# Hybrid attention and gated-recurrence block with a 32-expert top-4 mixture

A Trainium2 kernel in Tile, and a series of changes to it. Each change is traced through the code, then its result is given.

The kernel normalises 256 tokens and 16 meta tokens, projects them with weights split into `hi` and `lo` parts, runs attention and recurrent heads, and mixes the result back into `h`. A router picks four of 32 experts per token, and the experts are processed in 15 `UNITS` with 32, 64 or 128 slots per expert, with one-hot matmuls gathering rows into `XT` and spreading results back. Weight chunks of 16 KiB per partition stream through `ring` and the `rings` pools, and the eight PSUM banks are shared by the tags `pj` (2), `g` (2) and `s` (4). The last two units add straight into four `total` banks, and a loop under `tc.If(anyv > 0)` handles experts with more tokens than their capacity. Recorded tile accesses order the engines, and a slot passes on once every access of its tile is done.

## The inputs

The reference program's inputs, by name, type and shape:

~~~text
x: float32 [1, 256, 1024]
meta_tokens: float32 [16, 1024]
ln_emb_g: float32 [1024]
ln_emb_b: float32 [1024]
w_in: float32 [1, 1024, 3584]
lambda_q1: float32 [1, 64]
lambda_k1: float32 [1, 64]
lambda_q2: float32 [1, 64]
lambda_k2: float32 [1, 64]
subln_g: float32 [1, 128]
hgrn_lb_table: float32 [2, 512]
hgrn_norm_g: float32 [1, 128]
w_out: float32 [1, 1024, 1024]
ln1_g: float32 [1, 1024]
ln1_b: float32 [1, 1024]
w_router: float32 [1, 1024, 32]
b_router: float32 [1, 32]
w_gate_up: float32 [1, 32, 1024, 2048]
b_gate_up: float32 [1, 32, 2048]
w_down: float32 [1, 32, 1024, 1024]
b_down: float32 [1, 32, 1024]
ln2_g: float32 [1, 1024]
ln2_b: float32 [1, 1024]
~~~

## The kernel

This version passes the check below. Parts that the changes do not touch are left out, as marked.

~~~python
import math
from contextlib import ExitStack
import numpy as np
import concourse.bacc as bacc
import concourse.bass as bass
import concourse.tile as tile
from concourse import mybir
from concourse.bass_utils import run_bass_kernel_spmd
F32 = mybir.dt.float32
F32R = mybir.dt.float32r
I32 = mybir.dt.int32
U32 = mybir.dt.uint32
AF = mybir.ActivationFunctionType
OP = mybir.AluOpType
PSUM = mybir.MemoryType.PSUM if hasattr(mybir, "MemoryType") else bass.MemoryType.PSUM
P = 128
D = 1024
T = 256
NM = 16
L = T + NM
NE = 32
SL = 64
KT = D // P
ALPHA = 2.0 ** 0.25
LAM0 = 0.8 - 0.6 * math.exp(0.0)
EPS = 1e-5
RING, RAW, SPL, T1, T4 = 6, 4, 3, 9, 4
PIECES = ([j for m in range(4) for j in (16 + m, 12 + m)] + [20, 21, 22, 23, 24, 25, 26, 27]
          + [j for m in range(4) for j in (m, 4 + m)] + [8, 9, 10, 11])
HEADS = [4, 5, 6, 7, 0, 1, 2, 3]
C_ID, C_TRI, C_ONE, C_IOTA, C_IOTA1 = 0, 128, 256, 384, 416
C_KC = C_IOTA1 + P
C_KR, C_GRP, C_SEL = C_KC + 2, C_KC + 2 + NE, C_KC + 4 + NE
C_CAP = C_SEL + 2 * 2
NC_CONST = C_CAP + NE
E_ROT, E_COS = 0, 128
E_SIN, E_MSK = E_COS + L, E_COS + 2 * L
NC_MIX = E_MSK + 5 * 64
V_EG, V_EB, V_SUB, V_HN, V_LB, V_LAM, V_G1, V_B1 = 0, 8, 16, 17, 18, 26, 30, 38
NC_VEC, NC_VEC0 = 46, 16
STEPS = """
both 0, pad 0
# ... lines 43 to 73 left out
NS = 2
UNITS = [(64, (0, 1)), (32, (28, 29, 30, 31)), (128, (2,)), (64, (18, 19)), (64, (16, 17)), (64, (14, 15)), (64, (12, 13)),
         (64, (5,)), (64, (10, 11)), (128, (3,)), (64, (8, 9)), (32, (24, 25, 26, 27)), (128, (4,)),
         (32, (20, 21, 22, 23)), (64, (6, 7))]
def constants():
# ... lines 79 to 82 left out
    c[:, C_ONE:C_ONE + P] = 1.0
    c[:, C_IOTA:C_IOTA + NE] = np.arange(NE)
    c[:, C_IOTA1:C_IOTA1 + P] = np.arange(1, P + 1)
    e = np.arange(NE)
    key = np.where(e < NS, 1e6 - e, NE - 1 - e)
    c[:, C_KC] = key[i % NE]
    c[:, C_KC + 1] = 6 * (i % NE)
    c[:, C_KR:C_KR + NE] = key
    for j in range(2):
        c[:, C_GRP + j] = i // NE % 2 == j
        for r in range(NS):
            c[:, C_SEL + j * NS + r] = (i // NE % 2 == j) & (i % NE == r)
    for w, unit in UNITS:
        c[:, C_CAP + np.array(unit)] = w
    x = np.zeros((P, NC_MIX), np.float32)
    rot = np.zeros((P, P), np.float32)
    for m in range(2):
        for j in range(32):
            rot[m * 64 + j, m * 64 + 32 + j] = -1.0
            rot[m * 64 + 32 + j, m * 64 + j] = 1.0
    x[:, E_ROT:E_ROT + P] = rot.T
    pos = np.arange(L, dtype=np.float32)
    inv = (1.0 / (np.float32(10000.0) ** (np.arange(0, 64, 2, dtype=np.float32) / np.float32(64)))).astype(np.float32)
    ang = (pos[:, None] * inv[None, :]).astype(np.float32)
    ang = np.concatenate([ang, ang, ang, ang], axis=1).T
    x[:, E_COS:E_COS + L] = np.cos(ang)
    x[:, E_SIN:E_SIN + L] = np.sin(ang)
    for lv, m in enumerate((1, 2, 4, 8, 16)):
        tt = np.arange(P).reshape(-1, 2, m)[:, 1].reshape(-1)
        x[:, E_MSK + lv * 64:E_MSK + lv * 64 + 64] = (
            (i[:, None] // (2 * m) == tt[None, :] // (2 * m)) & ((i[:, None] // m) % 2 == 0))
    return c, x
def build(ctx, tc, x, meta, consts_d, mixc_d, vecs_d, rows_d, win_d, wout_d, wr_d, br_d, bgu_d, bdn_d, wexp_d, out):
    nc = tc.nc
    cpool = ctx.enter_context(tc.tile_pool(name="cpool", bufs=1))
    small = ctx.enter_context(tc.tile_pool(name="small", bufs=2))
    ps = ctx.enter_context(tc.tile_pool(name="ps", bufs=2, space=bass.MemoryType.PSUM))
# ... lines 120 to 122 left out
    wpool = wst.enter_context(tc.tile_pool(name="wpool", bufs=1, side="right"))
    rawst = ExitStack()
    pool = rawst.enter_context(tc.tile_pool(name="pro", bufs=1, side="right"))
    ring = ctx.enter_context(tc.tile_pool(name="ring", bufs=RING))
    def slot(name):
        return ring.tile([P, 4096], F32, name=name, tag="w")
    c4, c1, c2, c3 = (slot("c%d" % i) for i in range(4))
    def bank(tag):
        return ps.tile([P, 512], F32, name="ps_" + tag, tag=tag, bufs=4 if tag == "s" else 2)
    def t1(name, shape=(P, L), dt=F32):
        return cpool.tile(list(shape), dt, name=name, tag="t1", bufs=T1)
    def t4(name, shape=(P, D), dt=F32):
        return cpool.tile(list(shape), dt, name=name, tag="t4", bufs=T4)
    h = cpool.tile([P, 2, D], F32, name="h")
    con = cpool.tile([P, NC_CONST], F32, name="con")
    vec = cpool.tile([P, NC_VEC], F32, name="vec")
    mixc = pool.tile([P, NC_MIX], F32, name="mixc")
# ... lines 140 to 142 left out
    def fetch(i):
        t = pool.tile([P, 1024], F32, name="wraw", tag="raw", bufs=RAW)
        nc.sync.dma_start(t, win_d[i] if i < 28 else wout_d[i - 28])
        wraw[i] = t
    parts = {}
    def split(i):
        raw = wraw.pop(i)
        hi = wpool.tile([P, 1024], F32R, name="whi", tag="hi", bufs=SPL)
        lo = wpool.tile([P, 1024], F32R, name="wlo", tag="lo", bufs=SPL)
        nc.scalar.copy(hi, raw)
        nc.vector.tensor_tensor(lo, raw, hi.bitcast(F32), op=OP.subtract)
        parts[i] = (hi, lo)
        if i + RAW < 36:
            fetch(i + RAW)
    epst = cpool.tile([P, 1], F32, name="epst")
    nc.vector.memset(epst, EPS)
    warm = small.tile([P, 1], F32, name="warm", bufs=1)
# ... lines 160 to 170 left out
    wr = cpool.tile([P, KT, NE], F32, name="wr")
    br = cpool.tile([1, NE], F32, name="br")
    brb = cpool.tile([P, NE], F32, name="brb")
    bgu = cpool.tile([P, 2, 512], F32R, name="bgu")
# ... lines 175 to 177 left out
    def row_bcast(r, name):
        t = pool.tile([P, D], F32, name=name, tag="raw", bufs=RAW)
        nc.sync.dma_start(t, bass.AP(tensor=rows_d.tensor, offset=rows_d.offset + r * D, ap=[[0, P], [1, D]]))
        return t
    def ln_stats(src, n, nm):
        st = small.tile([P, 2, 6], F32, name="st_" + nm, tag="st", bufs=3)
        for c in range(2):
            nc.vector.bn_stats(st[:n, c, :], src[:, c * 512:(c + 1) * 512])
        mv = small.tile([P, 2], F32, name="mv_" + nm, tag="mv", bufs=3)
        nc.vector.bn_aggr(mv[:n], st[:n])
        sd = small.tile([P, 1], F32, name="sd_" + nm, tag="sd", bufs=3)
        nc.scalar.activation(sd[:n], mv[:n, 1:2], AF.Sqrt, bias=epst[:n], scale=1.0)
        rs = small.tile([P, 1], F32, name="rs_" + nm, tag="rs", bufs=3)
# ... lines 191 to 193 left out
    hL7 = pool.tile([P, L], F32R, name="hL7")
# ... lines 195 to 197 left out
    tb = [bank(t) for t in ("pj", "pj", "g", "g", "s", "s", "s", "s")]
    def keep_busy(dst, n):
        for _ in range(n):
            nc.tensor.matmul(dst, ident, ident, start=True, stop=True)
    keep_busy(tb[7][:, 384:512], 9)
    for src, n, c0, more in ((hm[:, :], NM, 0, 2), (h[:, 0, :], P, NM, 5), (h[:, 1, :], P, NM + P, 4)):
        mu, rs = ln_stats(src, n, "e")
        if c0 > NM:
            nmr = small.tile([P, 1], F32, name="nmr")
# ... lines 207 to 220 left out
    lb = cpool.tile([P, 4], F32, name="lb")
    olb = cpool.tile([P, 4], F32, name="olb")
    nlam = cpool.tile([P, 1], F32, name="nlam")
    sub8 = cpool.tile([P, 1], F32, name="sub8")
    def bounds():
        nc.sync.dma_start(vec[:, NC_VEC0:], vecs_d[:, NC_VEC0:])
        lbd = small.tile([P, 4], F32, name="lbd", bufs=1)
        nc.vector.tensor_tensor(lbd, vec[:, V_LB:V_LB + 4], vec[:, V_LB + 4:V_LB + 8], op=OP.subtract)
        nc.scalar.activation(lb, lbd, AF.Sigmoid)
        nc.vector.tensor_scalar(olb, lb, -1.0, 1.0, op0=OP.mult, op1=OP.add)
        nc.vector.tensor_scalar(sub8, vec[:, V_SUB:V_SUB + 1], 1.0 - LAM0, None, op0=OP.mult)
    def lam():
        lp = small.tile([64, 2], F32, name="lp", bufs=1)
        nc.vector.tensor_tensor(lp, vec[0:64, V_LAM:V_LAM + 2], vec[0:64, V_LAM + 2:V_LAM + 4], op=OP.mult)
        b = bank("g")
        nc.tensor.matmul(b[:, 0:2], ones[0:64, :], lp, start=True, stop=True)
        le = small.tile([P, 2], F32, name="le", bufs=1)
        nc.scalar.activation(le, b[:, 0:2], AF.Exp)
        nc.vector.scalar_tensor_tensor(nlam, le[:, 1:2], -LAM0, le[:, 0:1], op0=OP.add, op1=OP.subtract)
    def router_fold(half):
        b = bank("g")
        if half == 0:
# ... lines 243 to 249 left out
            nc.vector.tensor_tensor(bgu[64:P], braw[64:P], bgu[64:P].bitcast(F32), op=OP.subtract)
            nc.vector.tensor_tensor(br, b[0:1, 0:NE], br, op=OP.add)
            nc.vector.tensor_tensor(wr, wr, vec[:, V_G1:V_G1 + 8][:, :, None].to_broadcast([P, KT, NE]), op=OP.mult)
            return
        nc.tensor.matmul(b[:, 0:NE], ones[0:1, :], br, start=True, stop=True)
        nc.tensor.matmul(b[:, P:P + KT * NE], ones, wr.rearrange("p k e -> p (k e)"), start=True, stop=True)
        nc.vector.tensor_copy(brb, b[:, 0:NE])
        sm = t1("wsum", (P, NE))
        nc.vector.tensor_reduce(sm, b[:, P:P + KT * NE].rearrange("p (k e) -> p e k", k=KT), axis=mybir.AxisListType.X,
                                op=OP.add)
        nc.vector.scalar_tensor_tensor(wr, sm[:, None, :].to_broadcast([P, KT, NE]), -1.0 / D, wr, op0=OP.mult, op1=OP.add)
    def residual():
        eg, eb = row_bcast(0, "eg"), row_bcast(1, "eb")
        for a in range(2):
            nc.vector.tensor_tensor(h[:, a, :], h[:, a, :], eg, op=OP.mult)
            nc.vector.tensor_tensor(h[:, a, :], h[:, a, :], eb, op=OP.add)
    rc, rings = [0], []
    def chunk(src, parts=1):
        i = rc[0]
        rc[0] += 1
        j = i if i < RING + 4 else (i - RING - 4) % (RING + 3)
        if i == RING + 1:
            t = cpool.tile([P, 4096], F32, name="wchunk", tag="yacc")
        elif j < RING:
            t = ring.tile([P, 4096], F32, name="wchunk", tag="w")
        else:
            t = rings[0 if j == RING else 1].tile([P, 4096], F32, name="wchunk", tag="w")
        for j in range(parts):
            js = slice(j * 4096 // parts, (j + 1) * 4096 // parts)
            nc.sync.dma_start(t[:, js], src[:, js])
        return t
    def project(i, n, post):
        whi, wlo = parts.pop(i)
        b = bank("pj")
        for k in range(KT):
            ks = slice(k * P, (k + 1) * P)
            for j, (w, v) in enumerate(((whi, hH[:, k]), (whi, hL[k]), (wlo, hH[:, k]))):
                nc.tensor.matmul(b[:, 0:n], w[:, ks], v[:, L - n:L], start=(k == 0 and j == 0),
                                 stop=(k == KT - 1 and j == 2))
        post(b[:, 0:n])
    def both(i):
# ... lines 291 to 301 left out
    def part(c, o, n, rows=P):
        return c[0:rows, o:o + n]
# ... lines 304 to 306 left out
    Tns = [part(c3, 3584, 512), pool.tile([P, 256], F32, name="Tn1")]
    Tmns = [pool.tile([P, 32], F32, name="Tmn%d" % i) for i in range(2)]
    Tm = pool.tile([P, 4, NM], F32, name="Tm")
    Km = pool.tile([P, 4, NM], F32, name="Km")
# ... lines 311 to 313 left out
    vmt = pool.tile([P, 512], F32, name="vm")
# ... lines 315 to 324 left out
    def pad(i):
        if i == 0:
            nc.gpsimd.memset(part(c4, 1024, 1024), 0.0)
            nc.gpsimd.memset(vmt, 0.0)
        else:
            nc.gpsimd.memset(part(c3, 3424, 512), 0.0)
    def take(bufs, key):
        turn[key] = turn.get(key, -1) + 1
        return bufs[turn[key] % len(bufs)]
    yHL = cpool.tile([P, 2, 8, T], F32R, name="yHL", tag="yacc")
# ... lines 335 to 346 left out
    def post_q(m):
        def post(b):
            s = t1("sgq")
            nc.scalar.activation(s[:, 0:T], b, AF.Sigmoid)
            nc.vector.scalar_tensor_tensor(Qx[:, m, :], b, float(P) ** -0.5, s[:, 0:T], op0=OP.mult, op1=OP.mult)
        return post
    def post_g(m):
        def post(b):
            s = t1("sgg")
            nc.scalar.activation(s[:, 0:T], b, AF.Sigmoid)
            nc.vector.tensor_tensor(sg[:, m, :], b, s[:, 0:T], op=OP.mult)
        return post
# ... lines 359 to 415 left out
    def hg_meta():
        for c in range(2):
            b = bank("s")
            for j in range(2):
                nc.tensor.matmul(b[0:NM, j * T:(j + 1) * T], Km[:, 2 * c + j, :], Qx[:, 2 * c + j, :],
                                 start=True, stop=True)
            nc.scalar.copy(ATm[0:NM, 2 * c:2 * c + 2, :].rearrange("p h t -> p (h t)"), b[0:NM])
    def post_v(nm, m):
        def post(b):
            s = take(vts, "vt")
            nc.scalar.copy(s, b)
            vals[nm, m] = s
        return post
    def v_turn(nm, m):
        vx, vm = vals[nm]
        s = vals.pop((nm, m))
        c = bank("g")
        nc.tensor.transpose(c[0:NM, 0:P], s[:, 0:NM], ident)
        for a in range(2):
            nc.tensor.transpose(c[:, P + a * P:2 * P + a * P], s[:, NM + a * P:NM + (a + 1) * P], ident)
        nc.vector.tensor_copy(vm[0:NM, m * P:(m + 1) * P], c[0:NM, 0:P])
        nc.vector.tensor_copy(vx[:, :, m * P:(m + 1) * P], c[:, P:3 * P].rearrange("p (a t) -> p a t", a=2))
    rp = {}
    def post_r(key, n):
        def post(b):
            s = take(rss, "rs")
            nc.scalar.copy(s[:, 0:n], b)
            rp[key] = s
        return post
    def rope(key, dst, m, n):
        s = rp.pop(key)
        c = bank("g")
        nc.tensor.matmul(c[:, 0:n], mixc[:, E_ROT:E_ROT + P], s[:, 0:n], start=True, stop=True)
        t = t1("rt")
        nc.vector.tensor_tensor(t[:, 0:n], c[:, 0:n], mixc[:, E_SIN + L - n:E_SIN + L], op=OP.mult)
        nc.vector.tensor_tensor(s[:, 0:n], s[:, 0:n], mixc[:, E_COS + L - n:E_COS + L], op=OP.mult)
        nc.vector.tensor_tensor(dst[:, m, :], s[:, 0:n], t[:, 0:n], op=OP.add)
    os = {}
    def square(row, o):
        ss = small.tile([P, 2], F32, name="ss", bufs=3)
        for a in range(2):
            sq = t1("sq")
            nc.scalar.activation(sq[:, 0:P], o[:, a, :], AF.Square, accum_out=ss[:, a:a + 1])
        os[row] = (o, ss)
    def fin(row):
        o, ss = os.pop(row)
        nc.scalar.activation(ss, ss, AF.Sqrt, bias=epst, scale=1.0 / P)
        nc.vector.reciprocal(ss, ss)
        yt = t1("yt")[:, 0:T].rearrange("p (a v) -> p a v", a=2)
        nc.vector.tensor_tensor(yt, o, ss[:, :, None].to_broadcast([P, 2, P]), op=OP.mult)
        c = bank("g")[:, 0:T]
        for a in range(2):
# ... lines 468 to 478 left out
    def scores(hh, a):
# ... lines 480 to 484 left out
        mx = small.tile([P, 2], F32, name="mx", bufs=3)
# ... lines 486 to 490 left out
        z = small.tile([P, 2], F32, name="z", bufs=3)
# ... lines 492 to 511 left out
    def token_major(row, terms):
        o = bank("s")[:, 0:T].rearrange("p (a v) -> p a v", a=2)
        for a in range(2):
            for j, (w, v) in enumerate(terms[a]):
                nc.tensor.matmul(o[:, a, :], w, v, start=(j == 0), stop=(j == len(terms[a]) - 1))
        square(row, o)
    def out_a(hh):
        aTm, aT0 = aT.pop(hh)
        va, vam = vals["a"]
        hs = slice(hh * P, (hh + 1) * P)
        token_major(hh, [[(aTm[:, 0:P], vam[:, hs]), (aT0[:, 0:P], va[:, 0, hs])],
                         [(aTm[:, P:T], vam[:, hs]), (aT0[:, P:T], va[:, 0, hs]), (aT0[:, T:T + P], va[:, 1, hs])]])
    def out_b(hh):
        vb, vbm = vals["b"]
        hs = slice(hh * P, (hh + 1) * P)
        token_major(4 + hh, [[(ATm[:, hh, 0:P], vbm[:, hs]), (ATd[:, hh, 0, :], vb[:, 0, hs])],
                             [(ATm[:, hh, P:T], vbm[:, hs]), (ATx[:, hh, :], vb[:, 0, hs]),
                              (ATd[:, hh, 1, :], vb[:, 1, hs])]])
# ... lines 530 to 538 left out
    def prefetch(n):
        for _ in range(n):
            pre.append(chunk(wexp_d[len(pre)]))
    def begin(a):
        mix.append([bank("s" if a else "pj") for _ in range(2)])
    def mixin(a, n):
        k = HEADS[n]
        whi, wlo = parts[28 + n]
        for c in range(2):
            cs = slice(c * 512, (c + 1) * 512)
            for j in range(3):
                y = (yL if j == 1 else yH)[:, k]
                nc.tensor.matmul(mix[a][c], y[:, a * P:(a + 1) * P], (wlo if j == 2 else whi)[:, cs],
                                 start=(n == 0 and j == 0), stop=(n == KT - 1 and j == 2))
    def close():
        rawst.close()
        rings.append(ctx.enter_context(tc.tile_pool(name="ring2", bufs=1)))
# ... lines 556 to 565 left out
    rings.append(ctx.enter_context(tc.tile_pool(name="ring3", bufs=2, side="right")))
    prefetch(3)
    msk = cpool.tile([P, 2, NE], F32, name="msk")
    gat = cpool.tile([P, 2, NE], F32, name="gat")
    psm = cpool.tile([P, 2, NE], F32, name="psm")
    hTs, mus = {}, {}
    def total1(a):
        ha = h[:, a, :]
        for c in range(2):
            cs = slice(c * 512, (c + 1) * 512)
            nc.vector.scalar_tensor_tensor(ha[:, cs], ha[:, cs], ALPHA, mix[a][c], op0=OP.mult, op1=OP.add)
        mus[a] = ln_stats(ha, P, "l1")
    def turn1(a):
        hTs[a] = t4("h1T", (P, KT, P))
        for c in range(2):
            b = bank("s")
            for k in range(4):
                nc.tensor.transpose(b[:, k * P:(k + 1) * P], h[:, a, (c * 4 + k) * P:(c * 4 + k + 1) * P], ident)
            (nc.vector.tensor_copy if a and c else nc.scalar.copy)(hTs[a][:, c * 4:c * 4 + 4, :],
                                                                   b.rearrange("p (k t) -> p k t", t=P))
    lg = bank("g").rearrange("p (a q e) -> p a q e", a=2, q=8)
    def logits(a, ks):
        for k in ks:
            nc.tensor.matmul(lg[:, a, 0:4, :], hTs[a][:, k, :], wr[:, k, None, :].to_broadcast([P, 4, NE]),
                             start=(k == 0), stop=(k == KT - 1))
    ls = small.tile([P, 2, NE], F32, name="lgs", bufs=1)
    m8 = small.tile([P, 2, 8], F32, name="m8", bufs=1)
    def choose(a):
        nc.vector.scalar_tensor_tensor(ls[:, a, :], lg[:, a, 0, :], mus[a][1], brb, op0=OP.mult, op1=OP.add)
        i8 = small.tile([P, 8], U32, name="i8")
        nc.vector.max(m8[:, a, :], ls[:, a, :])
        nc.vector.max_index(i8, m8[:, a, :], ls[:, a, :])
        f8 = small.tile([P, 8], F32, name="f8")
        nc.vector.tensor_copy(f8, i8)
        eq = small.tile([P, 4, NE], F32, name="eq", bufs=1)
# ... lines 601 to 604 left out
    def position(a):
        nc.tensor.matmul(cn[:, a, :], con[:, C_TRI:C_TRI + P], msk[:, a, :], start=True, stop=(a == 0))
        if a:
            nc.tensor.matmul(cn[:, a, :], ones, msk[:, 0, :], start=False, stop=True)
        nc.vector.scalar_tensor_tensor(psm[:, a, :], cn[:, a, :], 1.0, msk[:, a, :], op0=OP.add, op1=OP.mult)
    def normal(a):
        mu, rs = mus[a]
        nmr = small.tile([P, 1], F32, name="nmr")
        nc.vector.scalar_tensor_tensor(nmr, mu, -1.0, rs, op0=OP.mult, op1=OP.mult)
        nc.scalar.activation(h[:, a, :], h[:, a, :], AF.Identity, bias=nmr, scale=rs)
    def weigh(a):
        nm = small.tile([P, 1], F32, name="nm")
        nc.vector.tensor_scalar(nm, m8[:, a, 0:1], -1.0, None, op0=OP.mult)
        ex = small.tile([P, NE], F32, name="ex")
        nc.scalar.activation(ex, ls[:, a, :], AF.Exp, bias=nm, scale=1.0)
        e4 = small.tile([P, 4], F32, name="e4")
        zz = small.tile([P, 1], F32, name="zz")
# ... lines 622 to 624 left out
    def hot(pc, n, w):
        G = t1("G", (P, 2, n, w))
        nc.vector.tensor_tensor(G, con[:, None, None, C_IOTA1:C_IOTA1 + w].to_broadcast([P, 2, n, w]),
                                pc[:, :, :, None].to_broadcast([P, 2, n, w]), op=OP.is_equal)
        return G
    def hot1(G, pc, n, a):
        w = P // n
        nc.vector.tensor_tensor(G[:, a], con[:, None, C_IOTA1:C_IOTA1 + w].to_broadcast([P, n, w]),
                                pc[:, a, :][:, :, None].to_broadcast([P, n, w]), op=OP.is_equal)
    def gather(G, amid=None):
        XT = t4("XT", (P, KT, P))
        ns = G.shape[2] * G.shape[3]
        bs = [bank("s") for _ in range(2)]
        for a in range(2):
            for k in range(KT):
                if amid and (a, k) == (0, 6):
                    amid()
                nc.tensor.matmul(bs[k // 4][:, k % 4 * P:k % 4 * P + ns], h[:, a, k * P:(k + 1) * P],
                                 G[:, a].rearrange("p n w -> p (n w)"), start=(a == 0 and k % 4 == 0),
                                 stop=(a == 1 and k % 4 == 3))
        for k in range(KT):
            src, gk, bk = bs[k // 4][:, k % 4 * P:k % 4 * P + ns], vec[:, V_G1 + k:V_G1 + k + 1], vec[:, V_B1 + k:V_B1 + k + 1]
            if k >= 4:
                nc.vector.tensor_scalar(XT[:, k, 0:ns], src, gk, bk, op0=OP.mult, op1=OP.add)
            else:
                nc.scalar.activation(XT[:, k, 0:ns], src, AF.Identity, bias=bk, scale=gk)
        return XT
    def gated(G, gc):
        Gg = t1("Gg", G.shape)
        nc.vector.tensor_tensor(Gg, G, gc[:, :, :, None].to_broadcast(G.shape), op=OP.mult)
        return Gg
    def turned(Gg):
        cb = bank("g")
        ns = Gg.shape[2] * Gg.shape[3]
        for a in range(2):
            nc.tensor.transpose(cb[0:ns, a * P:(a + 1) * P], Gg[:, a].rearrange("p n w -> p (n w)"), ident)
        C = t1("C", (P, 2, P))
        nc.vector.tensor_copy(C[0:ns], cb[0:ns, 0:T].rearrange("p (a t) -> p a t", a=2))
        return C[0:ns]
# ... lines 664 to 673 left out
    def act_turn(up):
        tr = bank("g")
        for c in range(2):
            nc.tensor.transpose(tr[:, c * P:(c + 1) * P], up[:, c * P:(c + 1) * P], ident)
        at = t1("at", (P, 2, P))
        nc.vector.tensor_copy(at, tr[:, 0:256].rearrange("p (c s) -> p c s", c=2))
        return at
    def bias_of(src, w):
        t = t1("sel", (P, 256), F32R)
        k = 6 if w == 32 else 2
        src = src[:, 2:4] if k == 2 and src.shape[1] == 6 else src
        nc.gpsimd.tensor_copy(t[:, 0:k * w].rearrange("p (j w) -> p j w", j=k), src.to_broadcast([P, k, w]))
        return t[:, 0:k * w]
    def expert64(X, Y, u, w, sel, amid=()):
        def then(p):
            for q, f in amid:
                if p == q:
                    f()
        def gate_up(pp, half=None):
            gu = bank("pj")
            nc.tensor.matmul(gu, sel, bgu[:, pp], start=True, stop=False)
            for kh in range(2):
                wv = w(pp * 2 + kh).rearrange("p (k c) -> p k c", k=4)
                for k in range(4):
                    for ab in range(2):
                        nc.tensor.matmul(gu[ab * 64:(ab + 1) * 64, :], X[:, kh * 4 + k, u * SL:(u + 1) * SL],
                                         wv[:, k, ab * 512:(ab + 1) * 512], start=False, stop=(kh == 1 and k == 3))
                if half and kh == 0:
                    half()
                then(pp * 2 + kh)
            return swiglu(gu)
        def down(c):
            wv = w(4 + c).rearrange("p (f c) -> p f c", f=KT)
            for f in range(KT):
                if len(aTs) == f // 4:
                    aTs.append(act_turn(ups[1]))
                for ab in range(2):
                    nc.tensor.matmul(dn[c][ab * 64:(ab + 1) * 64, 0:256],
                                     aTs[f // 4][:, f % 2, f // 2 % 2 * 64:f // 2 % 2 * 64 + 64],
                                     wv[:, f, ab * 256:(ab + 1) * 256], start=(f == 0), stop=(f == KT - 1))
                if c == 1 and f == 1:
                    then(6)
            for ab in range(2):
                nc.scalar.copy(
                    Y[u * 64:(u + 1) * 64, c * 512 + ab * 256:c * 512 + (ab + 1) * 256],
                    dn[c][ab * 64:(ab + 1) * 64, 0:256])
        ups = [gate_up(0)]
        aTs = []
        ups.append(gate_up(1, lambda: aTs.append(act_turn(ups[0]))))
        then(4)
        if any(p == 4 for p, _ in amid):
            aTs.append(act_turn(ups[1]))
        dn = [bank("pj") for _ in range(2)]
        down(0)
        then(5)
        down(1)
    def expert128(X, Y, w, sel, amid=()):
        def then(p):
            for q, f in amid:
                if p == q:
                    f()
        def gate_up(pp):
            gus = [bank("s" if pp else "pj") for _ in range(2)]
            for ab in range(2):
                nc.tensor.matmul(gus[ab], sel[:, ab * P:(ab + 1) * P], bgu[:, pp], start=True, stop=False)
            for kh in range(2):
                wv = w(pp * 2 + kh).rearrange("p (k c) -> p k c", k=4)
                for ab in range(2):
                    for k in range(4):
                        nc.tensor.matmul(gus[ab], X[:, kh * 4 + k, :], wv[:, k, ab * 512:(ab + 1) * 512],
                                         start=False, stop=(kh == 1 and k == 3))
                then(pp * 2 + kh)
            return [swiglu(g) for g in gus]
        def down(c):
            wv = w(4 + c).rearrange("p (f c) -> p f c", f=KT)
            for f in range(KT):
                nc.tensor.matmul(dn[c], aT[f // 2][:, f % 2, :], wv[:, f, :], start=(f == 0), stop=(f == KT - 1))
            (nc.vector.tensor_copy if c else nc.scalar.copy)(Y[:, c * 512:(c + 1) * 512], dn[c])
        ups = gate_up(0)
        ups += gate_up(1)
        aT = [act_turn(v) for v in ups[0:2]]
        then(4)
        aT += [act_turn(v) for v in ups[2:4]]
        dn = [bank("pj") for _ in range(2)]
        down(0)
        then(5)
        down(1)
    def expert32(X, Y, u, w, sel, amid=()):
        def then(p):
            for q, f in amid:
                if p == q:
                    f()
        us = slice(u * 32, (u + 1) * 32)
        gu = bank("pj")
        for pp in range(2):
            nc.tensor.matmul(gu, sel[:, 64 - 64 * pp:192 - 64 * pp], bgu[:, pp], start=(pp == 0), stop=False)
        for kh in range(2):
            wv = [w(pp * 2 + kh).rearrange("p (k c) -> p k c", k=4) for pp in range(2)]
            for k in range(4):
                for q in range(4):
                    nc.tensor.matmul(gu[q * 32:(q + 1) * 32, :], X[:, kh * 4 + k, us],
                                     wv[q // 2][:, k, q % 2 * 512:(q % 2 + 1) * 512], start=False,
                                     stop=(kh == 1 and k == 3))
            then(kh * 2)
            then(kh * 2 + 1)
        up = swiglu(gu)
        then(4)
        at = act_turn(up)
        dn = bank("pj")
        wv = [w(4 + c).rearrange("p (f c) -> p f c", f=KT) for c in range(2)]
        for f in range(KT):
            for q in range(4):
                nc.tensor.matmul(dn[q * 32:(q + 1) * 32, 0:256], at[:, f % 2, f // 2 * 32:(f // 2 + 1) * 32],
                                 wv[q // 2][:, f, q % 2 * 256:(q % 2 + 1) * 256], start=(f == 0), stop=(f == KT - 1))
            if f == 3:
                then(5)
        for q in range(4):
            nc.scalar.copy(Y[us, q * 256:(q + 1) * 256], dn[q * 32:(q + 1) * 32, 0:256])
    def spread(q):
        row = late["both"][:, 2 + q, :]
        for c in range(2):
            b = bank("s")
            nc.tensor.matmul(b, ones[0:1, :], row[0:1, c * 512:(c + 1) * 512], start=True, stop=True)
            nc.scalar.copy(row[:, c * 512:(c + 1) * 512], b)
    def combine(C, Y):
        acc = late["both"]
        for a in range(2):
            for c in range(2):
                cs = slice(c * 512, (c + 1) * 512)
                o = bank("s")
                nc.tensor.matmul(o, C[:, a, :], Y[0:C.shape[0], cs], start=True, stop=True)
                nc.vector.tensor_tensor(acc[:, a, cs], acc[:, a, cs], o, op=OP.add)
    def dynamic(e6, parts=1):
        return lambda i: chunk(wexp_d[bass.ds(e6 + i, 1)].rearrange("a p c -> p (a c)"), parts if i > 2 else 1)
    def weights(r, parts=1):
        if r < NS:
            return lambda i: pre[r * 6 + i] if r * 6 + i < len(pre) else chunk(wexp_d[r * 6 + i])
        return dynamic(nc.sync.value_load(ordi[0:1, r:r + 1], min_val=0, max_val=(NE - 1) * 6), parts)
    perm = small.tile([P, NE], F32, name="perm", bufs=1)
    cc = small.tile([P, 1], F32, name="cc", bufs=1)
    ordi = cpool.tile([1, 65], I32, name="ordi")
    sels = cpool.tile([P, 6, NE], F32, name="sels")
    psms = cpool.tile([P, 2, NE], F32, name="psms")
    gats = cpool.tile([P, 2, NE], F32, name="gats")
    def ranks():
        b = bank("g")
        for a in range(2):
            for q in range(4):
                nc.tensor.matmul(b[q * NE:(q + 1) * NE, 0:1], msk[:, a, :], ones[:, 0:1], start=(a == 0), stop=(a == 1))
        for a in range(2):
            nc.tensor.matmul(b[:, NE:2 * NE], ones, msk[:, a, :], start=(a == 0), stop=(a == 1))
        nc.vector.tensor_copy(cc, b[:, 0:1])
        kc = small.tile([P, 1], F32, name="kc", bufs=1)
        nc.vector.scalar_tensor_tensor(kc, cc, float(NE), con[:, C_KC:C_KC + 1], op0=OP.mult, op1=OP.add)
        kr = small.tile([P, NE], F32, name="kr", bufs=1)
        nc.vector.scalar_tensor_tensor(kr, b[:, NE:2 * NE], float(NE), con[:, C_KR:C_KR + NE], op0=OP.mult, op1=OP.add)
        rk = small.tile([P, 1], F32, name="rk", bufs=1)
        nc.vector.tensor_scalar(kr, kr, kc, 0.0, op0=OP.is_gt, op1=OP.add, accum_out=rk)
        nc.vector.tensor_scalar(perm, con[:, C_IOTA:C_IOTA + NE], rk, None, op0=OP.is_equal)
    def places():
        b = bank("g")
        nc.tensor.matmul(b[0:1, 0:NE], con[0:NE, C_KC + 1:C_KC + 2], perm[0:NE, :], start=True, stop=True)
        nc.tensor.matmul(b[0:1, NE:2 * NE], cc[0:NE, :], perm[0:NE, :], start=True, stop=True)
        ordf = small.tile([1, 65], F32, name="ordf", bufs=1)
        nc.vector.tensor_copy(ordf[:, 0:NE], b[0:1, 0:NE])
        nc.vector.tensor_tensor(ordf[:, NE:2 * NE], b[0:1, NE:2 * NE], con[0:1, C_CAP:C_CAP + NE], op=OP.is_gt)
        nc.vector.tensor_reduce(ordf[:, 64:65], ordf[:, NE:2 * NE], axis=mybir.AxisListType.X, op=OP.max)
        nc.vector.tensor_copy(ordi, ordf)
# ... lines 842 to 852 left out
    def places_turn():
        late["pT"] = pT = t1("pT", (NE, 2, P))
        for a in range(2):
            b = bank("g")
            nc.tensor.transpose(b[0:NE, 0:P], psm[:, a, :], ident)
            nc.scalar.copy(pT[:, a, :], b[0:NE, 0:P])
# ... lines 859 to 869 left out
    def load_rows():
        late["both"] = acc = cpool.tile([P, 4, D], F32, name="acc", tag="yacc")
        for q in range(2):
            nc.scalar.dma_start(acc[0:1, 2 + q, :], rows_d[4 + q:5 + q, :])
        nc.scalar.dma_start(acc[0:1, 0, :], rows_d[2:3, :])
# ... lines 875 to 899 left out
    G = t1("G", (P, 2, 2, SL))
# ... lines 901 to 904 left out
    XT = gather(G, lambda: (position(1), hot1(G, psm[:, :, 0:2], 2, 1)))
    total, Cs, Ys, Gs = {}, {}, {}, {}
    coming = {0: XT}
    def span(i):
        return slice(UNITS[i][1][0], UNITS[i][1][-1] + 1)
    def one_hots(i):
        Gs[i] = hot(psms[:, :, span(i)], len(UNITS[i][1]), UNITS[i][0])
        coming[i] = gather(Gs[i])
    def slot_gates(i):
        Cs[i] = turned(gated(Gs[i], gats[:, :, span(i)]))
    def weigh_first():
        for a in range(2):
            weigh(a)
        Gs[0] = gated(G, gat[:, :, 0:2])
    def turn_first():
        gates_turn()
        Cs[0] = turned(Gs[0])
    def begin_total():
        for a in range(2):
            total[a] = [bank("s") for _ in range(2)]
            for c in range(2):
                nc.tensor.matmul(total[a][c], ident, late["both"][:, a, c * 512:(c + 1) * 512], start=True, stop=False)
    def add_total(i, c):
        for a in range(2):
            nc.tensor.matmul(total[a][c], Cs[i][:, a, :], Ys[i][:, c * 512:(c + 1) * 512], start=False, stop=(i == end))
    chosen = {}
    def choose_bias(i, r):
        src = con[:, C_SEL:C_SEL + 2 * NS].rearrange("p (j r) -> p j r", j=2) if r < NS else sels
        chosen[r] = bias_of(src[:, :, r:r + 1], UNITS[i][0])
    line = [(i, r) for i, (_, unit) in enumerate(UNITS) for r in unit]
    choose_bias(*line.pop(0))
    end = len(UNITS) - 1
    for i, (w, unit) in enumerate(UNITS):
        XT = coming.pop(i)
        Ys[i] = t4("Y")
        for u, r in enumerate(unit):
            amid = []
            if u == 0 and i and i < end:
                amid.append((4, lambda: combine(Cs.pop(i - 1), Ys.pop(i - 1))))
            if u == 0 and i == end:
                amid += [(c, lambda c=c: add_total(end - 1, c)) for c in range(2)]
            if u and i == end:
                amid.append((6, lambda: add_total(end, 0)))
            if i in (end - 2, end - 1) and u == len(unit) - 1:
                amid.append((3, lambda: spread(i - end + 2)))
            if i == 0:
                amid += [(0, ranks), (0, weigh_first), (1, places), (2, turn_first), (2, places_turn), (3, sort)] if u == 0 else []
            if i == 0 and u == 1:
                amid.append((3, load_rows))
            if i == 1 and u == 0:
                amid.insert(0, (2, begin_acc))
            if u == len(unit) - 1 and i == end - 1:
                amid += [(1, lambda: one_hots(end)), (4, begin_total), (5, lambda: slot_gates(end))]
            elif u == len(unit) - 1 and i < end:
                amid += [(4, lambda: one_hots(i + 1)), (5, lambda: slot_gates(i + 1))]
            sel = chosen.pop(r)
            if line:
                j, q = line.pop(0)
                choose_bias(j, q)
            if w == 32:
                expert32(XT, Ys[i], u, weights(r), sel, amid)
            elif w == 64:
                expert64(XT, Ys[i], u, weights(r, 4 if i == end and u else 1), sel, amid)
            else:
                expert128(XT, Ys[i], weights(r), sel, amid)
    add_total(end, 1)
    ov = out.rearrange("(a p) d -> p a d", p=P)
    acc = late["both"]
    def finish(src):
        g2, b2 = acc[:, 2, :], acc[:, 3, :]
        st = small.tile([P, 2, 2, 6], F32, name="st_l2", bufs=1)
        mv = small.tile([P, 2, 2], F32, name="mv_l2", bufs=1)
        rs = small.tile([P, 2], F32, name="rs_l2", bufs=1)
        nmr = small.tile([P, 2], F32, name="nmr_l2", bufs=1)
        for c in range(2):
            for a in range(2):
                nc.vector.bn_stats(st[:, a, c, :], src(a, c))
                if c:
                    nc.vector.bn_aggr(mv[:, a, :], st[:, a])
                    nc.scalar.activation(rs[:, a:a + 1], mv[:, a, 1:2], AF.Sqrt, bias=epst, scale=1.0)
        res = [t4("res") for _ in range(2)]
        for a in range(2):
            nc.vector.reciprocal(rs[:, a:a + 1], rs[:, a:a + 1])
            nc.vector.scalar_tensor_tensor(nmr[:, a:a + 1], mv[:, a, 0:1], -1.0, rs[:, a:a + 1], op0=OP.mult, op1=OP.mult)
        for a in range(2):
            nc.scalar.activation(res[a][:, 0:512], src(a, 0), AF.Identity, bias=nmr[:, a:a + 1], scale=rs[:, a:a + 1])
        for a in range(2):
            f0, f1 = res[a][:, 0:512], res[a][:, 512:1024]
            nc.vector.scalar_tensor_tensor(f1, src(a, 1), mv[:, a, 0:1], g2[:, 512:1024], op0=OP.subtract, op1=OP.mult)
            nc.vector.scalar_tensor_tensor(f1, f1, rs[:, a:a + 1], b2[:, 512:1024], op0=OP.mult, op1=OP.add)
            eng = nc.vector if a else nc.gpsimd
            eng.tensor_tensor(f0, f0, g2[:, 0:512], op=OP.mult)
            eng.tensor_tensor(f0, f0, b2[:, 0:512], op=OP.add)
            for c, f in ((0, f0), (1, f1)):
                (nc.scalar if c else nc.sync).dma_start(ov[:, a, c * 512:(c + 1) * 512], f)
    finish(lambda a, c: total[a][c])
    for a in range(2):
        for c in range(2):
            nc.scalar.copy(acc[:, a, c * 512:(c + 1) * 512], total[a][c])
    order.close()
    anyv = nc.values_load(ordi[0:1, 64:65], min_val=0, max_val=1)
    with tc.If(anyv > 0):
        with tc.For_i(0, NE, 1) as r:
            ovr = nc.values_load(ordi[0:1, bass.ds(r + NE, 1)], min_val=0, max_val=1)
            with tc.If(ovr > 0):
                pc = small.tile([P, 2, 1], F32, name="pc", bufs=1)
                gc = small.tile([P, 2, 1], F32, name="gc", bufs=1)
                sc = small.tile([P, 6, 1], F32, name="sc", bufs=1)
                nc.vector.tensor_copy(pc, psms[:, :, bass.ds(r, 1)])
                nc.vector.tensor_tensor(gc, pc, con[:, None, bass.ds(r + C_CAP, 1)].to_broadcast([P, 2, 1]), op=OP.is_gt)
                nc.vector.tensor_tensor(gc, gc, gats[:, :, bass.ds(r, 1)], op=OP.mult)
                nc.vector.tensor_copy(sc, sels[:, :, bass.ds(r, 1)])
                e6 = nc.sync.value_load(ordi[0:1, bass.ds(r, 1)], min_val=0, max_val=(NE - 1) * 6)
                for base in (0, P):
                    if base:
                        nc.vector.tensor_scalar(pc, pc, float(-base), None, op0=OP.add)
                    G = hot(pc, 1, P)
                    XT = gather(G)
                    C = turned(gated(G, gc))
                    Y = t4("Y")
                    expert128(XT, Y, dynamic(e6), bias_of(sc, P))
                    combine(C, Y)
        finish(lambda a, c: acc[:, a, c * 512:(c + 1) * 512])
def layouts(i):
    f = lambda a: np.ascontiguousarray(np.asarray(a))
    x = f(i["x"]).reshape(T, D)
    vec = np.zeros((P, NC_VEC), np.float32)
    vec[:, V_EG:V_EG + 8] = f(i["ln_emb_g"]).reshape(8, P).T
    vec[:, V_EB:V_EB + 8] = f(i["ln_emb_b"]).reshape(8, P).T
    vec[:, V_SUB] = f(i["subln_g"])[0]
    vec[:, V_HN] = f(i["hgrn_norm_g"])[0]
    vec[:, V_LB:V_LB + 8] = f(i["hgrn_lb_table"]).reshape(8, P).T
    vec[:, V_G1:V_G1 + 8] = f(i["ln1_g"])[0].reshape(8, P).T
    vec[:, V_B1:V_B1 + 8] = f(i["ln1_b"])[0].reshape(8, P).T
    vec[0:64, V_LAM:V_LAM + 4] = np.stack([f(i[k])[0] for k in ("lambda_q1", "lambda_q2", "lambda_k1", "lambda_k2")], 1)
    rows = np.stack([f(i["ln_emb_g"]), f(i["ln_emb_b"]), f(i["ln1_g"])[0], f(i["ln1_b"])[0], f(i["ln2_g"])[0],
                     f(i["ln2_b"])[0]])
    win = f(i["w_in"])[0].reshape(8, P, 28, P).transpose(2, 1, 0, 3).reshape(28, P, 1024)[PIECES]
    wout = f(i["w_out"])[0].reshape(8, P, 1024)[HEADS]
    wr = f(i["w_router"])[0].reshape(8, P, NE).transpose(1, 0, 2)
    br = f(i["b_router"])[0].reshape(1, NE)
    bgu = np.tile(f(i["b_gate_up"])[0].reshape(NE, 2, 2, 256, 2).transpose(2, 0, 1, 4, 3).reshape(64, 2, 512), (2, 1, 1))
    bdn = f(i["b_down"])[0]
    wexp = np.empty((NE, 6, P, 4096), np.float32)
    wexp[:, 0:4] = (f(i["w_gate_up"])[0].reshape(NE, 2, 4, P, 2, 2, 256, 2)
                    .transpose(0, 4, 1, 3, 2, 5, 7, 6).reshape(NE, 4, P, 4096))
    wexp[:, 4:6] = f(i["w_down"])[0].reshape(NE, 8, P, 2, 512).transpose(0, 3, 2, 1, 4).reshape(NE, 2, P, 4096)
    cc, xc = constants()
    return dict(x=x, meta=f(i["meta_tokens"]), consts=cc, mixc=xc, vecs=vec, rows=rows, win=win, wout=wout, wr=wr,
                br=br, bgu=bgu, bdn=bdn, wexp=wexp.reshape(NE * 6, P, 4096))
def kernel(**inputs):
    nc = bacc.Bacc("TRN2", target_bir_lowering=False, num_devices=1)
    arrays, args = {}, []
    for name, a in layouts(inputs).items():
        a = np.ascontiguousarray(a)
        arrays["in_" + name] = a
        args.append(nc.dram_tensor("in_" + name, a.shape, mybir.dt.from_np(a.dtype), kind="ExternalInput").ap())
    out = nc.dram_tensor("out_0", (T, D), F32, kind="ExternalOutput").ap()
# ... lines 1063 to 1067 left out
~~~

## The check

Each version is built for the chip and then run in the instruction-level simulator with its race detector on. The run must end, and the outputs must be finite and agree with the reference within bounds. A version can fail by a data race (a PSUM bank conflict among them), a semaphore race, a deadlock, NaN or inf, wrong values, a read of memory that it has not written, or a refusal by the build. The simulator fills memory that was never written with NaN and refuses most reads of bytes that still belong to an earlier tile. Tile gives a tile its slot at its first write; tiles of one tag take their slots in the order in which the code first writes them, while other ready work may be reordered; a deadlock over slots is found when the kernel is built.

## Change 1, to the kernel above

~~~diff
--- before.py
+++ after.py
@@ -684,7 +684,7 @@
         src = src[:, 2:4] if k == 2 and src.shape[1] == 6 else src
         nc.gpsimd.tensor_copy(t[:, 0:k * w].rearrange("p (j w) -> p j w", j=k), src.to_broadcast([P, k, w]))
         return t[:, 0:k * w]
-    def expert64(X, Y, u, w, sel, amid=()):
+    def expert64(X, Y, u, w, sel, amid=(), last=False):
         def then(p):
             for q, f in amid:
                 if p == q:
@@ -714,7 +714,7 @@
                 if c == 1 and f == 1:
                     then(6)
             for ab in range(2):
-                nc.scalar.copy(
+                (nc.vector.tensor_copy if last and c and ab else nc.scalar.copy)(
                     Y[u * 64:(u + 1) * 64, c * 512 + ab * 256:c * 512 + (ab + 1) * 256],
                     dn[c][ab * 64:(ab + 1) * 64, 0:256])
         ups = [gate_up(0)]
@@ -804,7 +804,7 @@
                 nc.tensor.matmul(o, C[:, a, :], Y[0:C.shape[0], cs], start=True, stop=True)
                 nc.vector.tensor_tensor(acc[:, a, cs], acc[:, a, cs], o, op=OP.add)
     def dynamic(e6, parts=1):
-        return lambda i: chunk(wexp_d[bass.ds(e6 + i, 1)].rearrange("a p c -> p (a c)"), parts if i > 2 else 1)
+        return lambda i: chunk(wexp_d[bass.ds(e6 + i, 1)].rearrange("a p c -> p (a c)"), parts if i > 2 else min(parts, 2) if i else 1)
     def weights(r, parts=1):
         if r < NS:
             return lambda i: pre[r * 6 + i] if r * 6 + i < len(pre) else chunk(wexp_d[r * 6 + i])
@@ -924,8 +924,8 @@
             total[a] = [bank("s") for _ in range(2)]
             for c in range(2):
                 nc.tensor.matmul(total[a][c], ident, late["both"][:, a, c * 512:(c + 1) * 512], start=True, stop=False)
-    def add_total(i, c):
-        for a in range(2):
+    def add_total(i, c, tiles=(0, 1)):
+        for a in tiles:
             nc.tensor.matmul(total[a][c], Cs[i][:, a, :], Ys[i][:, c * 512:(c + 1) * 512], start=False, stop=(i == end))
     chosen = {}
     def choose_bias(i, r):
@@ -944,7 +944,7 @@
             if u == 0 and i == end:
                 amid += [(c, lambda c=c: add_total(end - 1, c)) for c in range(2)]
             if u and i == end:
-                amid.append((6, lambda: add_total(end, 0)))
+                amid.append((6, lambda: add_total(end, 0, (0,))))
             if i in (end - 2, end - 1) and u == len(unit) - 1:
                 amid.append((3, lambda: spread(i - end + 2)))
             if i == 0:
@@ -964,9 +964,10 @@
             if w == 32:
                 expert32(XT, Ys[i], u, weights(r), sel, amid)
             elif w == 64:
-                expert64(XT, Ys[i], u, weights(r, 4 if i == end and u else 1), sel, amid)
+                expert64(XT, Ys[i], u, weights(r, 4 if i == end and u else 1), sel, amid, i == end and u)
             else:
                 expert128(XT, Ys[i], weights(r), sel, amid)
+    add_total(end, 0, (1,))
     add_total(end, 1)
     ov = out.rearrange("(a p) d -> p a d", p=P)
     acc = late["both"]
@@ -997,13 +998,53 @@
             eng.tensor_tensor(f0, f0, b2[:, 0:512], op=OP.add)
             for c, f in ((0, f0), (1, f1)):
                 (nc.scalar if c else nc.sync).dma_start(ov[:, a, c * 512:(c + 1) * 512], f)
-    finish(lambda a, c: total[a][c])
-    for a in range(2):
-        for c in range(2):
-            nc.scalar.copy(acc[:, a, c * 512:(c + 1) * 512], total[a][c])
+    def finish_first():
+        g2, b2 = acc[:, 2, :], acc[:, 3, :]
+        st = small.tile([P, 2, 2, 6], F32, name="st_l2", bufs=1)
+        mv = small.tile([P, 2, 2], F32, name="mv_l2", bufs=1)
+        rs = small.tile([P, 2], F32, name="rs_l2", bufs=1)
+        res = [t4("res") for _ in range(2)]
+        quarters = [(0, 0), (0, 1), (1, 0)]
+        z = {}
+        for a, c in quarters:
+            z[a, c] = bank("g" if c else "pj")
+            nc.tensor.matmul(z[a, c], ones[0:1, :], b2[0:1, c * 512:(c + 1) * 512], start=True, stop=False)
+        def centred(a, c):
+            cs = slice(c * 512, (c + 1) * 512)
+            nc.vector.scalar_tensor_tensor(res[a][:, cs], total[a][c], mv[:, a, 0:1], g2[:, cs], op0=OP.subtract,
+                                           op1=OP.mult)
+        diag = {}
+        def deviation(a):
+            nc.vector.reciprocal(rs[:, a:a + 1], rs[:, a:a + 1])
+            diag[a] = t1("diag", (P, P))
+            nc.vector.tensor_scalar(diag[a], ident, rs[:, a:a + 1], None, op0=OP.mult)
+        for a in range(2):
+            nc.vector.bn_stats(st[:, a, 0, :], total[a][0])
+        for a in range(2):
+            nc.vector.bn_stats(st[:, a, 1, :], total[a][1])
+            nc.vector.bn_aggr(mv[:, a, :], st[:, a])
+            nc.scalar.activation(rs[:, a:a + 1], mv[:, a, 1:2], AF.Sqrt, bias=epst, scale=1.0)
+            if a == 0:
+                centred(0, 0)
+        deviation(0)
+        centred(0, 1)
+        centred(1, 0)
+        deviation(1)
+        centred(1, 1)
+        for a, c in quarters:
+            cs = slice(c * 512, (c + 1) * 512)
+            nc.tensor.matmul(z[a, c], diag[a], res[a][:, cs], start=False, stop=True)
+            nc.scalar.copy(res[a][:, cs], z[a, c])
+            nc.sync.dma_start(ov[:, a, cs], res[a][:, cs])
+        nc.vector.scalar_tensor_tensor(res[1][:, 512:], res[1][:, 512:], rs[:, 1:2], b2[:, 512:], op0=OP.mult, op1=OP.add)
+        nc.scalar.dma_start(ov[:, 1, 512:], res[1][:, 512:])
+    finish_first()
     order.close()
     anyv = nc.values_load(ordi[0:1, 64:65], min_val=0, max_val=1)
     with tc.If(anyv > 0):
+        for a in range(2):
+            for c in range(2):
+                nc.scalar.copy(acc[:, a, c * 512:(c + 1) * 512], total[a][c])
         with tc.For_i(0, NE, 1) as r:
             ovr = nc.values_load(ordi[0:1, bass.ds(r + NE, 1)], min_val=0, max_val=1)
             with tc.If(ovr > 0):
~~~

This change ends with a new `finish_first`, which adds the bias and scales three quarters by matmuls into `z`, splits the final `add_total` and copies, and moves the copy of `total` into `acc` under `tc.If(anyv > 0)`. Two things are to be checked: whether each `z` group keeps its bias row until the `diag` matmul adds to it, and whether `total` still owns its banks when the conditional copies read them.

`bank` returns a `[P, 512]` F32 tile, so each `z` fills one 2 KiB bank: `z[0, 0]` and `z[1, 0]` take the two `pj` slots, `z[0, 1]` a `g` slot. The bias matmul has `start=True`, the `diag` matmul `start=False`, and both cover 128 partitions by 512 columns. The Trainium skill's page "PSUM — Partial Sum Buffer" states that a starting matmul clears written-bits in its own bank only, and that a later one adds where the bit is set. No other group owns these banks in between, so the bias stays.

`total` is four `bank("s")` tiles, and `s` has `bufs=4`. A tile is released after its last access, here the `nc.scalar.copy` inside `tc.If(anyv > 0)`. That block is scheduled as one unit, so the releases of these outside tiles follow its end. Inside it the loop's `gather` asks for `bs`, two `s` slots, with none free. `bs` waits for `total`, `total` for the block, the block for its loop, the loop for `bs`.

Verdict: it deadlocks.

Result: the version deadlocked.

~~~text
DeadlockException: Deadlock detected!
Tile ps_s_6785 (needed by I-6739, BassTileLoopBlock from kernel.py::1048) is waiting for a slot of tag 's' of pool 'ps' (bufs=4); all of that tag's slots are held by ps_s_6354, ps_s_6355, ps_s_6358, ps_s_6359.
If the tiles on a line above must be live at the same time, raise bufs= for their tag or give some of them another tag.
  line 1104, in kernel: with tile.TileContext(nc) as tc, ExitStack() as ctx:
~~~

## Change 2, to the kernel above

~~~diff
--- before.py
+++ after.py
@@ -684,7 +684,7 @@
         src = src[:, 2:4] if k == 2 and src.shape[1] == 6 else src
         nc.gpsimd.tensor_copy(t[:, 0:k * w].rearrange("p (j w) -> p j w", j=k), src.to_broadcast([P, k, w]))
         return t[:, 0:k * w]
-    def expert64(X, Y, u, w, sel, amid=()):
+    def expert64(X, Y, u, w, sel, amid=(), last=False):
         def then(p):
             for q, f in amid:
                 if p == q:
@@ -714,7 +714,7 @@
                 if c == 1 and f == 1:
                     then(6)
             for ab in range(2):
-                nc.scalar.copy(
+                (nc.vector.tensor_copy if last and c and ab else nc.scalar.copy)(
                     Y[u * 64:(u + 1) * 64, c * 512 + ab * 256:c * 512 + (ab + 1) * 256],
                     dn[c][ab * 64:(ab + 1) * 64, 0:256])
         ups = [gate_up(0)]
@@ -804,7 +804,7 @@
                 nc.tensor.matmul(o, C[:, a, :], Y[0:C.shape[0], cs], start=True, stop=True)
                 nc.vector.tensor_tensor(acc[:, a, cs], acc[:, a, cs], o, op=OP.add)
     def dynamic(e6, parts=1):
-        return lambda i: chunk(wexp_d[bass.ds(e6 + i, 1)].rearrange("a p c -> p (a c)"), parts if i > 2 else 1)
+        return lambda i: chunk(wexp_d[bass.ds(e6 + i, 1)].rearrange("a p c -> p (a c)"), parts if i > 2 else min(parts, 2) if i else 1)
     def weights(r, parts=1):
         if r < NS:
             return lambda i: pre[r * 6 + i] if r * 6 + i < len(pre) else chunk(wexp_d[r * 6 + i])
@@ -924,8 +924,8 @@
             total[a] = [bank("s") for _ in range(2)]
             for c in range(2):
                 nc.tensor.matmul(total[a][c], ident, late["both"][:, a, c * 512:(c + 1) * 512], start=True, stop=False)
-    def add_total(i, c):
-        for a in range(2):
+    def add_total(i, c, tiles=(0, 1)):
+        for a in tiles:
             nc.tensor.matmul(total[a][c], Cs[i][:, a, :], Ys[i][:, c * 512:(c + 1) * 512], start=False, stop=(i == end))
     chosen = {}
     def choose_bias(i, r):
@@ -944,7 +944,7 @@
             if u == 0 and i == end:
                 amid += [(c, lambda c=c: add_total(end - 1, c)) for c in range(2)]
             if u and i == end:
-                amid.append((6, lambda: add_total(end, 0)))
+                amid.append((6, lambda: add_total(end, 0, (0,))))
             if i in (end - 2, end - 1) and u == len(unit) - 1:
                 amid.append((3, lambda: spread(i - end + 2)))
             if i == 0:
@@ -964,9 +964,10 @@
             if w == 32:
                 expert32(XT, Ys[i], u, weights(r), sel, amid)
             elif w == 64:
-                expert64(XT, Ys[i], u, weights(r, 4 if i == end and u else 1), sel, amid)
+                expert64(XT, Ys[i], u, weights(r, 4 if i == end and u else 1), sel, amid, i == end and u)
             else:
                 expert128(XT, Ys[i], weights(r), sel, amid)
+    add_total(end, 0, (1,))
     add_total(end, 1)
     ov = out.rearrange("(a p) d -> p a d", p=P)
     acc = late["both"]
@@ -997,7 +998,47 @@
             eng.tensor_tensor(f0, f0, b2[:, 0:512], op=OP.add)
             for c, f in ((0, f0), (1, f1)):
                 (nc.scalar if c else nc.sync).dma_start(ov[:, a, c * 512:(c + 1) * 512], f)
-    finish(lambda a, c: total[a][c])
+    def finish_first():
+        g2, b2 = acc[:, 2, :], acc[:, 3, :]
+        st = small.tile([P, 2, 2, 6], F32, name="st_l2", bufs=1)
+        mv = small.tile([P, 2, 2], F32, name="mv_l2", bufs=1)
+        rs = small.tile([P, 2], F32, name="rs_l2", bufs=1)
+        res = [t4("res") for _ in range(2)]
+        quarters = [(0, 0), (0, 1), (1, 0)]
+        z = {}
+        for a, c in quarters:
+            z[a, c] = bank("g" if c else "pj")
+            nc.tensor.matmul(z[a, c], ones[0:1, :], b2[0:1, c * 512:(c + 1) * 512], start=True, stop=False)
+        def centred(a, c):
+            cs = slice(c * 512, (c + 1) * 512)
+            nc.vector.scalar_tensor_tensor(res[a][:, cs], total[a][c], mv[:, a, 0:1], g2[:, cs], op0=OP.subtract,
+                                           op1=OP.mult)
+        diag = {}
+        def deviation(a):
+            nc.vector.reciprocal(rs[:, a:a + 1], rs[:, a:a + 1])
+            diag[a] = t1("diag", (P, P))
+            nc.vector.tensor_scalar(diag[a], ident, rs[:, a:a + 1], None, op0=OP.mult)
+        for a in range(2):
+            nc.vector.bn_stats(st[:, a, 0, :], total[a][0])
+        for a in range(2):
+            nc.vector.bn_stats(st[:, a, 1, :], total[a][1])
+            nc.vector.bn_aggr(mv[:, a, :], st[:, a])
+            nc.scalar.activation(rs[:, a:a + 1], mv[:, a, 1:2], AF.Sqrt, bias=epst, scale=1.0)
+            if a == 0:
+                centred(0, 0)
+        deviation(0)
+        centred(0, 1)
+        centred(1, 0)
+        deviation(1)
+        centred(1, 1)
+        for a, c in quarters:
+            cs = slice(c * 512, (c + 1) * 512)
+            nc.tensor.matmul(z[a, c], diag[a], res[a][:, cs], start=False, stop=True)
+            nc.scalar.copy(res[a][:, cs], z[a, c])
+            nc.sync.dma_start(ov[:, a, cs], res[a][:, cs])
+        nc.vector.scalar_tensor_tensor(res[1][:, 512:], res[1][:, 512:], rs[:, 1:2], b2[:, 512:], op0=OP.mult, op1=OP.add)
+        nc.scalar.dma_start(ov[:, 1, 512:], res[1][:, 512:])
+    finish_first()
     for a in range(2):
         for c in range(2):
             nc.scalar.copy(acc[:, a, c * 512:(c + 1) * 512], total[a][c])
~~~

This change replaces the first `finish` call with `finish_first`, which finishes three output quarters through matmuls into `z`, and splits the last `add_total` and `Y` copies, leaving the copies into `acc` unconditional. Two things are to be checked: whether the `z` tiles get `pj` and `g` slots without a circular wait, and whether every `total` group is complete before `bn_stats` and `centred` read it.

In the last `expert64` the `pj` tiles are first written as `gu`, `gu`, `dn[0]`, `dn[1]`, then `z[0, 0]` and `z[1, 0]`. With two slots, `z[0, 0]` waits for `dn[0]` and `z[1, 0]` for `dn[1]`. Each `dn` is freed by two copies into `Y`, which need the down matmuls. `z[0, 1]` takes a `g` slot after tiles such as `tr`, emptied into `at`. None of these copies reads `z`, `diag` or `res`, so every wait points backwards and ends.

`end` is 14. Each of the four `total[a][c]` banks receives three matmuls: one in `begin_total` with `start=True`, then `add_total` for `end - 1` and for `end`. The last runs at `then(6)` for `(0, 0)` and after the unit loop for the other three, all ahead of `finish_first`. It waits for the scalar and vector copies into the columns of `Ys[end]` it reads, and `bn_stats` and `centred` wait for it. The four copies into `acc` are the final reads of `total`, so all four `s` slots are free before `tc.If`.

Verdict: it passes the check.

Result: the version passed the check.

## Change 3, on top of change 2

~~~diff
--- before.py
+++ after.py
@@ -1045,6 +1045,9 @@
     order.close()
     anyv = nc.values_load(ordi[0:1, 64:65], min_val=0, max_val=1)
     with tc.If(anyv > 0):
+        for a in range(2):
+            for c in range(2):
+                nc.scalar.copy(acc[:, a, c * 512:(c + 1) * 512], total[a][c])
         with tc.For_i(0, NE, 1) as r:
             ovr = nc.values_load(ordi[0:1, bass.ds(r + NE, 1)], min_val=0, max_val=1)
             with tc.If(ovr > 0):
~~~

This change repeats the four scalar copies of `total` into `acc` at the head of the `tc.If(anyv > 0)` block, keeping the unconditional copies before `order.close()`. Two things are to be checked: whether `total` still owns its `s` banks when the conditional copies read them, and whether those banks are released to `gather` and `combine` inside the loop without a wait that cannot end.

`total` is four `bank("s")` tiles, and the copies before `order.close()` end its use in the version it starts from. The added copies read the same four tiles again, inside `tc.If(anyv > 0)`. A tile is released once, after all its recorded accesses, so the banks still belong to `total` at the second reading. No write to them comes between the two sets, and the sums are intact. The first place holds.

The tag `s` has `bufs=4`, and `total` holds all four slots until that second reading is over. The conditional block is scheduled as one unit that nothing outside may enter, so the releases of tiles written before it and used inside it follow its end. Within the block, `tc.For_i` reaches `gather`, where `bs` asks for two `s` slots and finds none. `bs` waits for the release of `total`, the release for the end of the block, the block for its loop, and the loop for `bs`. The earlier copies free nothing, and the circle stands at build time whatever `anyv` holds.

Verdict: it deadlocks.

Result: the version deadlocked.

~~~text
DeadlockException: Deadlock detected!
Tile ps_s_6789 (needed by I-6743, BassTileLoopBlock from kernel.py::1051) is waiting for a slot of tag 's' of pool 'ps' (bufs=4); all of that tag's slots are held by ps_s_6354, ps_s_6355, ps_s_6358, ps_s_6359.
If the tiles on a line above must be live at the same time, raise bufs= for their tag or give some of them another tag.
  line 1107, in kernel: with tile.TileContext(nc) as tc, ExitStack() as ctx:
~~~
